# Expert block: one-block groups take their gate, up and down biases from a PSUM preset by the scalar engine, as two-block groups already do

A Trainium2 kernel in raw Bass, reviewed for correctness before it was run.

## The reference

~~~python
import jax, jax.numpy as jnp
from jax import lax
import numpy as np
D_MODEL = 1024
BATCH = 1
SEQ = 1024
DEPTH = 1
CHUNK = 64
Q_BLOCK = 2 * CHUNK
D_MIX = D_MODEL
ATTN_HEADS = 8
HEAD_DIM = 64
D_ATTN = ATTN_HEADS * HEAD_DIM
D_CONV = D_MIX - D_ATTN
CONV_WIDTH = 3
N_EXPERTS = 32
TOP_K = 4
D_EXPERT = D_MODEL
SWIGLU_LIMIT = 7.0
SWIGLU_ALPHA = 1.702
MOE_BLOCK = 128
N_MOD = 6
EPS = 1e-6
SPLITS = (D_ATTN, 2 * D_ATTN, 3 * D_ATTN, 3 * D_ATTN + ATTN_HEADS,
          3 * D_ATTN + ATTN_HEADS + D_CONV, 3 * D_ATTN + ATTN_HEADS + 2 * D_CONV)
D_IN_PROJ = 3 * D_ATTN + ATTN_HEADS + 3 * D_CONV
kernel_name = "hybrid_fox_shortconv_moe_adaln"
def rms_norm(x, w):
    xf = x.astype(jnp.float32)
    y = xf * lax.rsqrt(jnp.mean(xf * xf, axis=-1, keepdims=True) + EPS)
    return (y * w.astype(jnp.float32)).astype(x.dtype)
def forgetting_attention(q, k, v, log_f):
    s_len = q.shape[2]
    cum = jnp.cumsum(log_f, axis=-1)
    scale = HEAD_DIM ** -0.5
    outs = []
    for i in range(s_len // Q_BLOCK):
        q0, q1 = i * Q_BLOCK, (i + 1) * Q_BLOCK
        s = jnp.einsum('bhqd,bhkd->bhqk', q[:, :, q0:q1], k[:, :, :q1],
                       preferred_element_type=jnp.float32) * scale
        s = s + cum[:, :, q0:q1, None] - cum[:, :, None, :q1]
        q_pos = q0 + jnp.arange(Q_BLOCK)
        k_pos = jnp.arange(q1)
        s = jnp.where(k_pos[None, :] <= q_pos[:, None], s, -jnp.inf)
        p = jax.nn.softmax(s, axis=-1)
        outs.append(jnp.einsum('bhqk,bhkd->bhqd', p.astype(v.dtype), v[:, :, :q1]))
    return jnp.concatenate(outs, axis=2)
def causal_short_conv(u, w):
    s_len = u.shape[1]
    up = jnp.pad(u, ((0, 0), (CONV_WIDTH - 1, 0), (0, 0)))
    y = w[0] * up[:, 0:s_len]
    for j in range(1, CONV_WIDTH):
        y = y + w[j] * up[:, j:j + s_len]
    return y
def moe_ffn(h, w_router, b_router, w_gate_up, b_gate_up, w_down, b_down):
    bsz, s_len, d = h.shape
    t = bsz * s_len
    hf = h.reshape(t, d)
    logits = jnp.einsum('td,de->te', hf, w_router, preferred_element_type=jnp.float32) \
        + b_router.astype(jnp.float32)
    top_logits, top_idx = lax.top_k(logits, TOP_K)
    top_w = jax.nn.softmax(top_logits, axis=-1)
    n_assign = t * TOP_K
    flat_e = top_idx.reshape(n_assign)
    order = jnp.argsort(flat_e)
    sorted_e = flat_e[order]
    sorted_tok = (order // TOP_K).astype(jnp.int32)
    sorted_w = top_w.reshape(n_assign)[order]
    counts = jnp.bincount(flat_e, length=N_EXPERTS)
    padded = (counts + MOE_BLOCK - 1) // MOE_BLOCK * MOE_BLOCK
    pad_end = jnp.cumsum(padded)
    pad_start = pad_end - padded
    start = jnp.cumsum(counts) - counts
    dest = pad_start[sorted_e] + (jnp.arange(n_assign) - start[sorted_e])
    n_blocks = -(-n_assign // MOE_BLOCK) + N_EXPERTS
    n_rows = n_blocks * MOE_BLOCK
    row_tok = jnp.zeros((n_rows,), jnp.int32).at[dest].set(sorted_tok)
    row_w = jnp.zeros((n_rows,), jnp.float32).at[dest].set(sorted_w)
    block_e = jnp.minimum(
        jnp.searchsorted(pad_end, jnp.arange(n_blocks) * MOE_BLOCK, side='right'), N_EXPERTS - 1)
    xb = hf[row_tok].reshape(n_blocks, MOE_BLOCK, d)
    def expert_block(args):
        xe, e = args
        gu = xe @ w_gate_up[e] + b_gate_up[e]
        gate, up = jnp.split(gu, 2, axis=-1)
        gate = jnp.minimum(gate, SWIGLU_LIMIT)
        up = jnp.clip(up, -SWIGLU_LIMIT, SWIGLU_LIMIT)
        act = gate * jax.nn.sigmoid(SWIGLU_ALPHA * gate) * (up + 1)
        return act @ w_down[e] + b_down[e]
    yb = lax.map(expert_block, (xb, block_e))
    y_rows = yb.reshape(n_rows, d) * row_w[:, None].astype(yb.dtype)
    return jnp.zeros_like(hf).at[row_tok].add(y_rows).reshape(bsz, s_len, d)
def setup_inputs(seed: int = 0) -> dict:
    key = jax.random.key(seed)
    ks = jax.random.split(key, 20)
    L, D = DEPTH, D_MODEL
    nrm = jax.random.normal
    return {
        "x": nrm(ks[0], (BATCH, SEQ, D), jnp.float32),
        "c": nrm(ks[1], (BATCH, D), jnp.float32),
        "w_ada": nrm(ks[2], (L, D, N_MOD * D), jnp.float32) * (0.5 * D ** -0.5),
        "b_ada": nrm(ks[3], (L, N_MOD * D), jnp.float32) * 0.01,
        "norm1_w": 1.0 + 0.1 * nrm(ks[4], (L, D), jnp.float32),
        "w_in": nrm(ks[5], (L, D, D_IN_PROJ), jnp.float32) * D ** -0.5,
        "b_forget": 3.0 + 0.5 * nrm(ks[6], (L, ATTN_HEADS), jnp.float32),
        "q_norm_w": 1.0 + 0.1 * nrm(ks[7], (L, HEAD_DIM), jnp.float32),
        "k_norm_w": 1.0 + 0.1 * nrm(ks[8], (L, HEAD_DIM), jnp.float32),
        "conv_w": nrm(ks[9], (L, CONV_WIDTH, D_CONV), jnp.float32) * CONV_WIDTH ** -0.5,
        "attn_out_norm_w": 1.0 + 0.1 * nrm(ks[10], (L, D_ATTN), jnp.float32),
        "conv_out_norm_w": 1.0 + 0.1 * nrm(ks[11], (L, D_CONV), jnp.float32),
        "w_out": nrm(ks[12], (L, D_MIX, D), jnp.float32) * D_MIX ** -0.5,
        "norm2_w": 1.0 + 0.1 * nrm(ks[13], (L, D), jnp.float32),
        "w_router": nrm(ks[14], (L, D, N_EXPERTS), jnp.float32) * D ** -0.5,
        "b_router": nrm(ks[15], (L, N_EXPERTS), jnp.float32) * 0.01,
        "w_gate_up": nrm(ks[16], (L, N_EXPERTS, D, 2 * D_EXPERT), jnp.float32) * D ** -0.5,
        "b_gate_up": nrm(ks[17], (L, N_EXPERTS, 2 * D_EXPERT), jnp.float32) * 0.01,
        "w_down": nrm(ks[18], (L, N_EXPERTS, D_EXPERT, D), jnp.float32) * D_EXPERT ** -0.5,
        "b_down": nrm(ks[19], (L, N_EXPERTS, D), jnp.float32) * 0.01,
    }
def reference(x, c, w_ada, b_ada, norm1_w, w_in, b_forget, q_norm_w, k_norm_w, conv_w,
              attn_out_norm_w, conv_out_norm_w, w_out, norm2_w, w_router, b_router,
              w_gate_up, b_gate_up, w_down, b_down):
    bsz, s_len, _ = x.shape
    def to_heads(t):
        return t.reshape(bsz, s_len, ATTN_HEADS, HEAD_DIM).transpose(0, 2, 1, 3)
    for l in range(DEPTH):
        mod = jnp.einsum('bd,de->be', jax.nn.silu(c), w_ada[l]) + b_ada[l]
        sh1, sc1, g1, sh2, sc2, g2 = jnp.split(mod[:, None, :], N_MOD, axis=-1)
        h = rms_norm(x, norm1_w[l]) * (1 + sc1) + sh1
        proj = h @ w_in[l]
        q, k, v, f_logit, gb, gc, u = jnp.split(proj, SPLITS, axis=-1)
        qh = rms_norm(to_heads(q), q_norm_w[l])
        kh = rms_norm(to_heads(k), k_norm_w[l])
        vh = to_heads(v)
        log_f = jax.nn.log_sigmoid((f_logit + b_forget[l]).astype(jnp.float32)).transpose(0, 2, 1)
        attn = forgetting_attention(qh, kh, vh, log_f)
        attn = attn.transpose(0, 2, 1, 3).reshape(bsz, s_len, D_ATTN)
        conv = gb * causal_short_conv(gc * u, conv_w[l])
        mixed = jnp.concatenate([rms_norm(attn, attn_out_norm_w[l]),
                                 rms_norm(conv, conv_out_norm_w[l])], axis=-1)
        x = x + g1 * (mixed @ w_out[l])
        h2 = rms_norm(x, norm2_w[l]) * (1 + sc2) + sh2
        x = x + g2 * moe_ffn(h2, w_router[l], b_router[l], w_gate_up[l], b_gate_up[l],
                             w_down[l], b_down[l])
    return x
_drawn_inputs = setup_inputs
def setup_inputs(seed=0):
    import zlib
    import numpy as np
    out = dict(_drawn_inputs(seed))
    spreads = {}
    factors = {'b_ada': 3.027,
     'q_norm_w': 3.563,
     'k_norm_w': 3.945,
     'b_router': 6.101,
     'b_gate_up': 29.273,
     'b_down': 35.677}
    for name, (base, spread) in spreads.items():
        noise = np.random.default_rng([zlib.crc32(name.encode()), seed]).standard_normal(out[name].shape)
        drawn = base * np.exp(spread * noise) if base else spread * noise
        out[name] = __import__('jax').numpy.asarray(drawn.astype(out[name].dtype))
    for name, factor in factors.items():
        out[name] = (out[name] * factor).astype(out[name].dtype)
    return out
~~~

## The kernel before

This version passed the check below.

Parts that the change does not touch are left out, as marked.

~~~python
import math
from contextlib import ExitStack
import concourse.bass as bass
from concourse import mybir
ALU = mybir.AluOpType
ACT = mybir.ActivationFunctionType
AX_X = mybir.AxisListType.X
F32 = mybir.dt.float32
F32R = mybir.dt.float32r
BF16 = mybir.dt.bfloat16
I32 = mybir.dt.int32
U32 = mybir.dt.uint32
P = 128
EPS = 1e-6
PAD = 128
NEG = -(2.0 ** 100)
class Chain:
    def __init__(self, eng, sem, start=0):
        self.eng, self.sem, self.start, self.n = eng, sem, start, 0
    def link(self, ins):
        ins.then_inc(self.sem, 1)
        self.n += 1
        self.eng.wait_ge(self.sem, self.start + self.n)
class Shared:
    def semaphores(self, nc):
        self.stages.append([])
        def sem(name):
            self.stages[-1].append(nc.alloc_semaphore(name=name))
# ... lines 29 to 35 left out
def shared(nc, ctx, a, out):
# ... lines 37 to 46 left out
    def sb(name, shape, dt, stack=ctx):
        return stack.enter_context(nc.sbuf_tensor(name, shape, dt))
    s.sb = sb
    dram = lambda name, shape, dt: nc.dram_tensor(name, shape, dt).ap()
# ... lines 51 to 69 left out
    s.psum = ctx.enter_context(nc.psum_tensor("psum", [P, 8, 512], F32))
    return s
def project_block(nc, s, a):
    T, D, NT, KT, CT, H, HD, HALF = s.T, s.D, s.NT, s.KT, s.CT, s.H, s.HD, s.HALF
    SW = 256
    PIECE = 2
    NP = KT // PIECE
    psum = s.psum
    DA, DC = s.DA, s.DC
    AW = 512
    NADA = 2 * 2 * D // AW
    AQ = AW // P
# ... lines 82 to 101 left out
    ON_ACT = ("q", "k", "gc")
# ... lines 103 to 105 left out
    with ExitStack() as ctx:
        def sb(name, shape, dt, stack=ctx):
            return stack.enter_context(nc.sbuf_tensor(name, shape, dt))
# ... lines 109 to 142 left out
        s.modacc = s.until_mixed.enter_context(nc.sbuf_tensor("modacc", [P, 4 * D], F32, side="right"))
# ... lines 144 to 171 left out
        NQK, NV = len(qk_units), len(v_units)
# ... lines 173 to 202 left out
        with nc.Block() as block:
# ... lines 204 to 323 left out
            def _(act):
# ... lines 325 to 328 left out
                act.wait_ge(c_in, 16)
                nc.scalar.activation(ce[:, 0:KT], cT[:, :], ACT.Exp, scale=-1.0).then_inc(csilu_e, 1)
                for i in range(NT):
                    act.wait_ge(x_in[i // 4], 16)
# ... lines 333 to 336 left out
                    if i % 4 == 3:
                        act.wait_ge(squares, i + 1)
                        act.wait_ge(consts, 1)
                        nc.scalar.activation(rs[:, i - 3:i + 1], ss[:, i - 3:i + 1], ACT.Sqrt, bias=s.eps[:, :],
                                             scale=1.0 / D).then_inc(xrs_ok, 1)
                act.wait_ge(rs_ok, 2)
                for i in range(NT // 2, NT):
                    nc.scalar.activation(xin[:, i, :], xin[:, i, :], ACT.Copy,
                                         scale=rs[:, NT + i:NT + i + 1]).then_inc(xnorm2, 1)
                def split_hi(j, pieces=range(NP)):
                    w = slabs[j][2]
# ... lines 348 to 350 left out
                    for q in pieces:
                        nc.scalar.activation(whi[j % 2][:, PIECE * q:PIECE * (q + 1), 0:w],
                                             raw[j % 2][:, PIECE * q:PIECE * (q + 1), 0:w],
                                             ACT.Copy).then_inc(whi_ok, 1)
                for u in range(2):
                    for kt in range(KT):
                        n = KT * u + kt
                        made, count = modulated(n)
                        if made is h32_act:
# ... lines 360 to 363 left out
                            nc.scalar.activation(h32[n % 2][:, :], psum[:, 5 + n % 3, :], ACT.Identity,
                                                 bias=shift1[:, kt:kt + 1], scale=gain1[:, kt:kt + 1]).then_inc(h32_act, 1)
                        if kt % PIECE == 0 and u == 0:
                            split_hi(0, [kt // PIECE])
                        act.wait_ge(made, count)
                        nc.scalar.activation(hhi[:, kt, u * HALF:(u + 1) * HALF], h32[n % 2][:, :],
                                             ACT.Copy).then_inc(hhi_ok, 1)
                        if kt % PIECE == 1 and u == 1:
                            split_hi(1, [kt // PIECE])
                        if u == 1 and kt in (1, 2):
                            act.wait_ge(unit_mm, kt)
                            nc.scalar.activation(qraw[kt - 1][:, :], psum[:, kt - 1, :], ACT.Copy).then_inc(ev_act, 1)
                def root(k, bank):
                    if k >= 2:
                        act.wait_ge(qn_ok, k - 1)
                    nc.scalar.activation(rstd[k % 2][:, :], psum[:, bank + k % 2, :], ACT.Sqrt,
                                         bias=s.eps[:, :]).then_inc(rstd_ok, 1)
                def q_hi(k):
                    act.wait_ge(qn_ok, k + 1)
                    if k >= 2:
                        act.wait_ge(q_st[k % 2], 32 * (k // 2))
                    else:
                        act.wait_ge(nolist_st, 32)
                    nc.scalar.activation(qhi[k % 2][:, :], stage[k % 2][:, :], ACT.Copy).then_inc(qhi_ok, 1)
                k = m = 0
                for n, (j, kind, ct, h, tile) in enumerate(units):
# ... lines 390 to 393 left out
                    if kind in "qk":
                        if k >= 2:
                            act.wait_ge(qn_ok, k - 1)
                            nc.scalar.activation(qraw[k % 2][:, :], src, ACT.Copy).then_inc(ev_act, 1)
                        k += 1
                    elif kind == "v":
                        if m >= 2:
                            act.wait_ge(v_st[m % 2], 16 * (m // 2))
                        nc.scalar.activation(vst[m % 2][:, :, 0, :], src[:, 0:SW].rearrange("p (g n) -> p g n", n=HD),
                                             ACT.Copy).then_inc(vhi_ok, 1)
                        m += 1
                    elif kind == "gc":
                        act.wait_ge(squares, NT)
                        nc.scalar.activation(s.convn[:, tile, h * HALF:(h + 1) * HALF], src,
                                             ACT.Copy).then_inc(ev_act, 1)
                    elif kind == "f":
                        act.wait_ge(fz_ok, 3 * h + 3)
                        nc.scalar.activation(fe[:, :], fa[:, :], ACT.Exp, scale=-1.0).then_inc(fe_ok, 1)
                        act.wait_ge(fe_ok, 2 * h + 1)
                        nc.scalar.activation(fa[:, :], fe[:, :], ACT.Ln, bias=1.0).then_inc(fe_ok, 1)
                    if n and units[n - 1][1] in "qk":
                        act.wait_ge(ms_mm, n)
# ... lines 416 to 643 left out
def attention_block(nc, s, a):
    T, D, NT, KT, H, HD = s.T, s.D, s.NT, s.KT, s.H, s.HD
    psum = s.psum
    QB = 4
    NU = H * NT // QB
    chunks = [(u, kt) for u in range(NU) for kt in range(QB * (u % 2 + 1))]
    NCH = len(chunks)
    BLOCKS = H * NT
    R = 4
    TB, OB = 4, 7
# ... lines 654 to 681 left out
    PW = 2 * D
    NPIECE = 2 * KT
    with ExitStack() as ctx:
        def sb(name, shape, dt):
            return ctx.enter_context(nc.sbuf_tensor(name, shape, dt))
# ... lines 687 to 707 left out
        def scores_bank(n):
            L = (n % NT + 1) * P
            return psum[:, 2 * (n % 2):2 * (n % 2) + 2, :].rearrange("p b n -> p (b n)")[:, 0:L]
        with nc.Block() as block:
# ... lines 712 to 759 left out
            def _(act):
                def exp(n):
# ... lines 762 to 767 left out
                    nc.scalar.activation(probs(n)[:, 0:(i + 1) * P], scores_bank(n), ACT.Exp, bias=mn[:, n:n + 1],
                                         scale=-1.0, accum_out=rsum[:, n:n + 1]).then_inc(exp_ok, 1)
                def copy_out(u):
                    act.wait_ge(pv_mm, through(u))
                    if u >= 2:
                        act.wait_ge(fold_mm, u - 1)
                    nc.scalar.activation(outT[u % 2][:, :], psum[:, OB, :], ACT.Copy).then_inc(outT_ok, 1)
                for n in early:
                    exp(n)
                for c in range(NCH):
# ... lines 778 to 781 left out
                    nc.scalar.activation(pthi[c % R][:, 0:w], psum[:, TB + at_ring["chunk", c] % 3, 0:w],
                                         ACT.Copy).then_inc(pthi_ok, 1)
                    if copied(c) is not None:
                        copy_out(copied(c))
# ... lines 786 to 828 left out
            def _(pe):
# ... lines 830 to 834 left out
                def scores(n):
                    h, i = n // NT, n % NT
                    g = h % 2
                    if i == 0:
                        loaded = (h + 1) // 2
                        if loaded:
                            pe.wait_ge(qk_in[g], 96 * loaded)
                            pe.wait_ge(ext_in[g], 32 * loaded)
                    if n >= 2:
                        pe.wait_ge(exp_ok, n - 1)
                    L = (i + 1) * P
# ... lines 846 to 903 left out
def mixer_block(nc, s, a):
    T, D, NT, KT, CT, E, K4 = s.T, s.D, s.NT, s.KT, s.CT, s.E, s.TOPK
    psum = s.psum
    SL = 512
    NS = D // SL
    PIECE = 2
    NP = KT // PIECE
    with ExitStack() as ctx:
        def sb(name, shape, dt):
            return ctx.enter_context(nc.sbuf_tensor(name, shape, dt))
# ... lines 914 to 916 left out
        PARTS = (2, 3, 0, 1)
# ... lines 918 to 968 left out
        CHOOSE, PLACE = 6, 4
# ... lines 970 to 986 left out
        with nc.Block() as block:
# ... lines 988 to 1056 left out
            def _(act):
                def mean_square(i, b):
# ... lines 1059 to 1063 left out
                    nc.scalar.activation(st[b][:, 1:2], st[b][:, 0:1], ACT.Sqrt, bias=s.eps[:, :],
                                         scale=1.0 / s.DA).then_inc(ars_ok, 1)
                    if not isinstance(i, int) or i:
                        conv_hi(i, b)
                def conv_hi(i, b):
                    act.wait_ge(cn_ok, i + 1)
                    nc.scalar.activation(cthi[b][:, :, :], s.convn[:, :, bass.ds(i * P, P)], ACT.Copy).then_inc(athi_ok, 1)
                def attention_hi(i, b):
                    act.wait_ge(at_mm, i + 1)
                    nc.scalar.activation(athi[b][:, :], psum[:, 4, :], ACT.Copy).then_inc(athi_ok, 1)
                def h2(i, b):
                    if last(i):
                        act.wait_ge(h2_half, 1)
                        nc.scalar.activation(h2T[b][:, 0:KT // 2, :].rearrange("p k n -> p (k n)"), psum[:, 5, :],
                                             ACT.Copy).then_inc(h2_half_ok, 1)
                    act.wait_ge(h2_mm, i + 1)
                    if last(i):
                        nc.scalar.activation(h2T[b][:, KT // 2:, :].rearrange("p k n -> p (k n)"), psum[:, 6, :],
                                             ACT.Copy).then_inc(h2_ok, 1)
                        return
                    nc.scalar.activation(h2T[b][:, :, :].rearrange("p k n -> p (k n)"),
                                         psum[:, 5:7, :].rearrange("p b n -> p (b n)"), ACT.Copy).then_inc(h2_ok, 1)
                def last_square(i, b):
                    act.wait_ge(x1_half, 1)
# ... lines 1088 to 1096 left out
                    nc.scalar.activation(st[b][:, 4:5], st[b][:, 7:8], ACT.Sqrt, bias=st[b][:, 6:7],
                                         scale=1.0 / D).then_inc(xrs_ok, 1)
                def x1_square(i, b):
                    if last(i):
# ... lines 1101 to 1106 left out
                    nc.scalar.activation(st[b][:, 4:5], st[b][:, 3:4], ACT.Sqrt, bias=s.eps[:, :],
                                         scale=1.0 / D).then_inc(xrs_ok, 1)
                def step(t, b):
                    if there(t + 1):
# ... lines 1111 to 1117 left out
                def spread(n, dst, bank):
                    act.wait_ge(bc_mm, n)
                    nc.scalar.activation(dst[:, :], psum[:, bank:bank + 2, :].rearrange("p b n -> p (b n)"),
                                         ACT.Copy).then_inc(bc_ok, 1)
                conv_hi(0, 0)
                mean_square(0, 0)
                spread(1, gate1, 2)
                attention_hi(0, 0)
                for q in PARTS:
                    part = slice(PIECE * q, PIECE * (q + 1))
                    act.wait_ge(w_in[q], 16)
                    nc.scalar.activation(whi[1][:, part, :], s.slab[:, part, :], ACT.Copy).then_inc(whi_ok, 1)
                mean_square(1, 1)
                spread(3, shift2, 2)
# ... lines 1132 to 1321 left out
            def _(pe):
# ... lines 1323 to 1395 left out
                def positions(i, b):
                    pe.wait_ge(sel_ok, i + 1)
                    nc.tensor.matmul(psum[:, 7, 64:64 + E], tri[:, :], sel[b][:, :], start=True, stop=False)
                    nc.tensor.matmul(psum[:, 7, 64:64 + E], ones_bf[:, :], sel_before[:, :],
                                     start=False, stop=True).then_inc(pos_mm, 1)
                def step(t, b):
                    if there(t):
# ... lines 1403 to 1434 left out
def expert_block(nc, s, a, out):
    T, D, KT, E = s.T, s.D, s.KT, s.E
    psum = s.psum
    F = a["w_down"].shape[2]
    SL, HB = 512, P // 2
    ROWS = (P, HB)
    HELD = ((slice(0, P),), (slice(0, HB), slice(HB, P)))
    PARTS = (16, 32)
    GU, DN = 2 * F // SL, D // SL
    NRAW, NW = 6, 4
    KH = KT // 2
    LIMIT, ALPHA = 7.0, 1.702
    CAP = LIMIT / (1.0 + math.exp(-ALPHA * LIMIT))
    HALVES = [(j, h) for j in range(GU) for h in range(2)] + [(GU + j, h) for h in range(2) for j in range(DN)]
    NH = len(HALVES)
    LEAD = 3
    assert GU == 4 and DN == 2 and NH % NRAW == 0 and NH % NW == 0 and F == D
    with ExitStack() as ctx:
        def sb(name, shape, dt):
            return ctx.enter_context(nc.sbuf_tensor(name, shape, dt))
# ... lines 1455 to 1505 left out
        BIAS_STEP = {0: 1, 1: 2, 3: 3, 5: 4, 7: 5}
        PER_GROUP = consumed(NH - 1, 1)
        RAW_CRED, UP_CRED, Y_CRED, DN_CRED = 2 * NRAW, 4, 2 * DN, 2 * DN
        PRE_CRED, PRE = 1, 2 * (GU + DN - 1)
        ST_CRED = 16
        W_CRED = PER_GROUP - consumed(NH - NW - 1, 1)
        def wait_for_slot(eng, g, n, q):
# ... lines 1513 to 1516 left out
            elif j < GU:
                eng.wait_ge(gu_mm, 2 * GU * was + 2 * (j + 1))
            else:
                eng.wait_ge(dn_mm, DN_CRED + 2 * DN * was + 2 * (j - GU + 1))
        def groups(eng, body, wants_two=True):
            with eng.Fori(0, E) as e:
                gs = eng.value_load(s.table[0:1, 0, bass.ds(e, 1)], min_val=0, max_val=2 * E)
                ge = eng.value_load(s.table[0:1, 0, bass.ds(e + 1, 1)], min_val=1, max_val=2 * E)
                two_at = eng.value_load(s.table[0:1, 1, bass.ds(e, 1)], min_val=0, max_val=2 * E)
                with eng.Fori(gs, ge) as g:
                    if not wants_two:
                        body(e, gs, g, 1)
                    else:
                        with eng.If(g + 1 > two_at):
                            body(e, gs, g, 2)
                        with eng.Else():
                            body(e, gs, g, 1)
        def groups_ahead(eng, body):
            start, end, two_at, next_end, next_two = (eng.alloc_register(f"next_group_{n}") for n in range(5))
            def read_next(e):
# ... lines 1537 to 1551 left out
        def bias_at(j):
            return (j % 2) * F + (j // 2) * SL if j < GU else 2 * F + (j - GU) * SL
        def slot_row(eng, e, gs, g, b):
            row = nc.s_assert_within(
                e * T + (g - gs) * P + b * P, 0, E * T - P,
                skip_runtime_bounds_check_because="an expert has at most T tokens: its groups end within T rows")
            return eng.snap(row)
        def total(eng):
# ... lines 1560 to 1562 left out
        with nc.Block() as block:
            @block.sync
            def _(sp):
                gu = a["w_gate_up"][0].rearrange("e (h k p) n -> e h p k n", p=P, h=2)
                dn = a["w_down"][0].rearrange("e (h k p) n -> e h p k n", p=P, h=2)
                def vacated(g, n):
                    sp.wait_ge(wlo_ok, 2 * NH * g + 2 * n + 2)
                def load(e, g, n):
                    j, h = HALVES[n]
                    vacated(g, n)
                    if j < GU:
                        at = (j % 2) * F + (j // 2) * SL
                        src = gu[bass.ds(e, 1), h, :, :, at:at + SL]
                    else:
                        at = (j - GU) * SL
                        src = dn[bass.ds(e, 1), h, :, :, at:at + SL]
                    sp.dma_start(raw[n % NRAW], src.rearrange("e p k n -> (e p) k n")).then_inc(raw_in[n % NRAW], 16)
                for rows in (slice(0, E), slice(E, 2 * E)):
                    sp.dma_start(braw[rows, 0:2 * F], a["b_gate_up"][0]).then_inc(b_in, 16)
                    sp.dma_start(braw[rows, 2 * F:], a["b_down"][0]).then_inc(b_in, 16)
                def body(e, gs, g, blocks):
                    with sp.If(g > 0):
                        for n in range(4):
                            load(e, g, n)
                    for n in range(4, NH):
                        if n == NRAW:
                            with sp.If(g > 0):
                                bias(e, g, blocks)
                        load(e, g, n)
                def bias(e, g, blocks):
                    sp.wait_ge(preset, PRE_CRED + PRE * g)
                    if blocks == 1:
                        sp.sem_inc(bias_in, 32)
                    else:
                        load_bias(e)
                def load_bias(e):
                    for at, src in ((SL, a["b_gate_up"][0, :, SL:]), (2 * F, a["b_down"][0])):
                        width = src.shape[1]
                        sp.dma_start(bias_rows[:, at:at + width], src[bass.ds(e, 1), :].broadcast_to([P, width])
                                     ).then_inc(bias_in, 16)
                sp.sem_inc(wlo_ok, RAW_CRED)
                for i in range(2):
                    sp.sem_inc(raw_in[i], 16)
                sp.wait_ge(xg_in[0], 16)
                load(0, 0, 2)
                load_bias(0)
                load(0, 0, 3)
                sp.wait_ge(bhl_ok, 2)
                groups(sp, body)
                g = total(sp)
                for n in range(LEAD):
                    vacated(g, n)
                    sp.sem_inc(raw_in[n], 16)
            @block.gpsimd
            def _(pool):
                own = Chain(pool, pool_own)
                for b in range(2):
                    for n, rows in enumerate(HELD[b]):
                        pool.dma_start(entry[b][rows, :], s.list_d[b * P:b * P + ROWS[b], n:n + 4]).then_inc(entry_in[b], 16)
                def fetch(b, e, gs, g, real):
                    if not real:
                        pool.dma_start(entry[b][0:ROWS[b], :], s.list_d[0:ROWS[b], 0:4]).then_inc(entry_in[b], PARTS[b])
                        return
                    at = slot_row(pool, e, gs, g, b)
                    for n, rows in enumerate(HELD[b]):
                        pool.dma_start(entry[b][rows, :], s.list_d[bass.ds(at, ROWS[b]), n:n + 4]).then_inc(entry_in[b], 16)
                def gather(b, g, real):
                    pool.wait_ge(entry_in[b], PARTS[b] * (g + 1))
                    s.settle(pool)
                    if real:
                        src, index = (s.xn_d, entry[0][:, 0:1]) if b == 0 else (xn_halves, entry[1][:, 3:4])
                        pool.indirect_dma_start(out=xg[b][:, :], out_offset=None, in_=src[:, :],
                                                in_offset=bass.IndirectOffsetOnAxis(ap=index, axis=0)
# ... lines 1636 to 1642 left out
                def store(g):
                    pool.wait_ge(y_ok, Y_CRED + 2 * DN * g)
                    def scatter(b):
                        pool.indirect_dma_start(out=s.out,
                                                out_offset=bass.IndirectOffsetOnAxis(ap=dest[b][:, :], axis=0),
                                                in_=yst[b][:, :], in_offset=None, compute_op=ALU.add,
                                                bounds_check=T - 1, oob_is_err=False).then_inc(y_st[b], 16)
                    s.settle(pool)
                    scatter(0)
# ... lines 1652 to 1684 left out
                LINKS = 7
                def body(e, gs, g, blocks):
                    own = Chain(pool, pool_own, start + LINKS * g)
                    with pool.If(g > 0):
# ... lines 1689 to 1722 left out
            def _(act):
                def split(g, n):
                    act.wait_ge(raw_in[n % NRAW], 32 * g + 16 * (n // NRAW) + 16)
                    for q in range(2):
                        part = slice(2 * q, 2 * q + 2)
                        wait_for_slot(act, g, n, q)
                        nc.scalar.activation(whi[n % NW][:, part, :], raw[n % NRAW][:, part, :],
                                             ACT.Copy).then_inc(whi_ok, 1)
                def xt(count):
                    for h in range(2):
                        act.wait_ge(xt_mm[0], 2 * (count - 1) + h + 1)
                        nc.scalar.activation(xthi[:, KH * h:KH * (h + 1), :].rearrange("p k n -> p (k n)"),
                                             psum[:, 6 + h, :], ACT.Copy).then_inc(xthi_ok[0], 1)
                def xt_two(count):
                    act.wait_ge(xt_mm[1], 2 * count)
                    nc.scalar.activation(folded(xt2[:, :, 0:HB]), unfolded(psum[:, 6, :]), ACT.Copy).then_inc(xthi_ok[1], 2)
                def gated(g, i, b, sh):
                    if b == 0:
                        act.wait_ge(gu_mm, 2 * GU * g + 2 * (2 * i) + (b + 1) * sh)
                        gate = psum[:, 2 * ((2 * i) % 3), :]
                    else:
                        act.wait_ge(gate_sum, 2 * g + i + 1)
                        gate = gate_two[:, :]
                    nc.scalar.activation(sg[b][:, :], gate, ACT.Gelu_apprx_sigmoid).then_inc(sg_ok, sh)
                def low_rows(to, j):
                    return nc.scalar.activation(to, psum[HB:P, 2 * (j % 3) + 1, :], ACT.Copy)
                def gate_rows(g, i):
                    act.wait_ge(gu_mm, 2 * GU * g + 2 * (2 * i) + 2)
                    low_rows(gate_two[:, :], 2 * i).then_inc(gate_low, 1)
                def up_rows(g, i):
                    act.wait_ge(gu_mm, 2 * GU * g + 2 * (2 * i + 1) + 2)
                    low_rows(up_two[:, :], 2 * i + 1).then_inc(up_low, 1)
                def y_rows(g, jd):
                    act.wait_ge(dn_mm, DN_CRED + 2 * DN * g + 2 * jd + 2)
                    low_rows(y_two[jd][:, :], GU + jd).then_inc(y_low, 1)
                def turned(g, i, b, sh):
                    act.wait_ge(at_mm, pair_count(g, i, b, sh))
                    if b == 0:
                        nc.scalar.activation(athi[:, 4 * i:4 * i + 4, :].rearrange("p k n -> p (k n)"),
                                             psum[:, 6, :], ACT.Copy).then_inc(athi_ok, sh)
                    else:
                        nc.scalar.activation(folded(at2[:, 4 * i:4 * i + 4, 0:HB]),
                                             unfolded(psum[:, 7, 0:SL // 2]), ACT.Copy).then_inc(athi_ok, sh)
                def bias_first(g, j):
                    if j == 1:
                        act.wait_ge(bias_in, 32 * (g + 1))
                    if j in (1, 2):
                        act.wait_ge(y_ok, 2 * DN * g + 2 * j)
                    if j == 4:
                        act.wait_ge(up_ok, UP_CRED + pair_count(g, 0, 1, 1))
                    one = 1.0 if j < GU and j % 2 else 0.0
                    for b, share in enumerate((1.0, 0.5)):
                        nc.scalar.activation(psum[:, 2 * (j % 3) + b, :], bias_rows[:, bias_at(j):bias_at(j) + SL],
                                             ACT.Copy, bias=one * share, scale=share).then_inc(preset, 1)
                def body(e, g, blocks, read_next):
                    sh = 2 // blocks
                    if blocks == 2:
                        xt_two(g + 1)
                    else:
                        act.sem_inc(preset, PRE)
                        act.sem_inc(xthi_ok[1], 2)
                        for copied in (gate_low, up_low):
                            act.sem_inc(copied, 2)
                    for n in range(NH):
                        if n == 6:
                            for b in range(blocks):
                                turned(g, 0, b, sh)
                        if n in (2, 6):
                            gated(g, n // 4, 0, sh)
                            if blocks == 2:
                                gate_rows(g, n // 4)
                                gated(g, n // 4, 1, sh)
                        if n in (4, 8) and blocks == 2:
                            up_rows(g, n // 4 - 1)
                        if n == 9:
                            for b in range(blocks):
                                turned(g, 1, b, sh)
                        if n == 5:
                            read_next(e)
                        if blocks == 2 and n in BIAS_STEP:
                            bias_first(g, BIAS_STEP[n])
                        if n == 10:
                            xt(g + 2)
                        if n == 11:
                            if blocks == 2:
                                y_rows(g, 0)
                            else:
                                act.sem_inc(y_low, 2)
                        if n + LEAD < NH:
                            split(g, n + LEAD)
                        else:
                            split(g + 1, n + LEAD - NH)
                    if blocks == 2:
                        y_rows(g, 1)
                nc.scalar.activation(sg[0][:, 0:1], s.eps[:, :], ACT.Gelu_apprx_sigmoid).then_inc(bhi_ok, 1)
                act.sem_inc(y_ok, Y_CRED)
                act.sem_inc(preset, PRE_CRED)
                split(0, 0)
                split(0, 1)
                act.wait_ge(b_in, 16 * 4)
                nc.scalar.activation(bhl[0:2 * E, 0:SL], braw[0:2 * E, 0:SL], ACT.Copy).then_inc(bhi_ok, 1)
                xt(1)
                act.wait_ge(bup_ok, 1)
                nc.scalar.activation(bhl[0:2 * E, SL:], braw[0:2 * E, SL:], ACT.Copy).then_inc(bhi_ok, 1)
                split(0, 2)
                groups_ahead(act, body)
            @block.vector
            def _(dve):
# ... lines 1831 to 1853 left out
                def clipped(g, i, b, sh):
                    dve.wait_ge(gu_mm, 2 * GU * g + 2 * (2 * i + 1) + (b + 1) * sh)
                    if b == 0:
                        value = psum[:, 2 * ((2 * i + 1) % 3), :]
# ... lines 1858 to 1887 left out
                def output(g, jd, b, sh):
                    dve.wait_ge(dn_mm, DN_CRED + 2 * DN * g + 2 * jd + (b + 1) * sh)
                    dve.wait_ge(y_st[b], ST_CRED + 16 * (g + 1))
                    dve.wait_ge(roww_ok, g + 1)
# ... lines 1892 to 1894 left out
                    else:
                        dve.wait_ge(y_low, 2 * g + jd + 1)
                        both_halves(y_two[jd][:, :], GU + jd).then_inc(y_sum, 1)
                        dve.wait_ge(y_sum, 2 * g + jd + 1)
                        value = y_two[jd][:, :]
                    nc.vector.scalar_tensor_tensor(yst[b][:, cols], value, roww[b][:, 0:1],
                                                   s.gate2[0:ROWS[b], cols], ALU.mult, ALU.mult).then_inc(y_ok, sh)
                def body(e, g, blocks, read_next):
                    sh = 2 // blocks
                    dve.wait_ge(pick_free, g + 1)
                    nc.vector.tensor_scalar(pick[:, :], rowe[:, :], colf[:, bass.ds(e, 1)], None,
                                            ALU.is_equal).then_inc(pick_ok, 1)
# ... lines 1907 to 1952 left out
                dve.wait_ge(consts, 1)
                groups_ahead(dve, body)
            @block.tensor
            def _(pe):
                pe.sem_inc(w_free, W_CRED)
                pe.sem_inc(dn_mm, DN_CRED)
                pe.sem_inc(pick_free, 1)
                def xt(b, count):
                    pe.wait_ge(xg_in[b], 16 * count)
                    for k in range(KT // len(HELD[b])):
                        mm = nc.tensor.transpose(turned_x[:, k, :], xg[b][:, k * P:(k + 1) * P], s.ident[:, :])
                        if k % KH == KH - 1:
                            mm.then_inc(xt_mm[b], b + 1)
                def turn(g, i, b, sh):
                    pe.wait_ge(act_ok, pair_count(g, i, b, sh))
                    for t in range(4 // len(HELD[b])):
                        mm = nc.tensor.transpose(psum[:, 6 + b, t * P:(t + 1) * P], act_t[b][:, t * P:(t + 1) * P],
                                                 s.ident[:, :])
                    mm.then_inc(at_mm, sh)
                def vacated(g, j, b, sh):
                    if j == 0:
                        pe.wait_ge(up_ok, UP_CRED + 4 * g)
                    elif j in (1, 2):
                        pe.wait_ge(y_ok, 2 * DN * g + 2 * j)
                    elif j == 3:
                        pe.wait_ge(sg_ok, pair_count(g, 0, b, sh))
                    elif j == 4:
                        pe.wait_ge(up_ok, UP_CRED + pair_count(g, 0, b, sh))
                    else:
                        pe.wait_ge(sg_ok, pair_count(g, 1, b, sh))
                def half(g, n, b, sh, blocks):
                    j, h = HALVES[n]
                    to = psum[:, 2 * (j % 3) + b, :]
                    loaded = blocks == 2 and j > 0
                    if h == 0 and loaded:
                        pe.wait_ge(preset, PRE_CRED + PRE * g + 2 * (j - 1) + b + 1)
                    elif h == 0:
                        vacated(g, j, b, sh)
                    if j == 0:
                        pe.wait_ge(xt_ok[b], 2 * (g + 1))
                    if j >= GU:
                        pe.wait_ge(at_ok, pair_count(g, h, b, sh))
                    def bias(last):
                        at = bias_at(j)
                        if b == 0 and j < 2:
                            pe.wait_ge(bhl_ok, j + 1)
                        mm = nc.tensor.matmul(to[0:ROWS[b], :], pick[:, 0:ROWS[b]], bhl[:, at:at + SL], start=False, stop=last)
                        if j == (GU + DN - 1 if blocks == 1 else 0) and b == blocks - 1:
                            mm.then_inc(pick_free, 1)
                        return mm
                    closes = h == 1 and j == 0 and b == 0
                    if h == 1 and not closes and not loaded:
                        bias(False)
                    if b == 0:
                        hi, lo = (xthi, xtlo) if j < GU else (athi, atlo)
                        products = ((hi, whi), (hi, wlo), (lo, whi))
                    else:
                        hilo = xt2 if j < GU else at2
                        products = ((hilo, whi), (hilo, wlo))
                    for k in range(KH):
                        if b == 0 and k % 2 == 0:
                            pe.wait_ge(wlo_ok, RAW_CRED + 2 * NH * g + 2 * n + k // 2 + 1)
                        for q, (m_, w_) in enumerate(products):
                            mm = nc.tensor.matmul(to, m_[:, KH * h + k, :], w_[n % NW][:, k, :],
                                                  start=(h == 0 and k == 0 and q == 0 and not loaded),
                                                  stop=(h == 1 and k == KH - 1 and q == len(products) - 1 and not closes),
                                                  skip_group_check=loaded)
                        if b == blocks - 1 and k % 2 == 1 and counted(n, k // 2):
                            mm.then_inc(w_free, 1)
                    if closes:
                        pe.wait_ge(pick_ok, g + 1)
                        mm = bias(True)
                    if h == 1:
                        mm.then_inc(gu_mm if j < GU else dn_mm, sh)
                def body(e, gs, g, blocks):
                    sh = 2 // blocks
                    if blocks == 2:
                        pe.wait_ge(xt_ok[0], 2 * (g + 1))
                        xt(1, g + 1)
                    else:
                        pe.sem_inc(xt_mm[1], 2)
                    for b in range(blocks):
                        half(g, 0, b, sh, blocks)
                        half(g, 1, b, sh, blocks)
                    for n in range(2, NH):
                        if n == 6:
                            for b in range(blocks):
                                turn(g, 0, b, sh)
                        if n == 9:
                            for b in range(blocks):
                                turn(g, 1, b, sh)
                        if n == 10:
# ... lines 2045 to 2050 left out
                xt(0, 1)
                groups(pe, body)
def build(nc, arrays, out):
    with ExitStack() as ctx:
# ... lines 2055 to 2071 left out
_INS = ['x', 'c', 'w_ada', 'b_ada', 'norm1_w', 'w_in', 'b_forget', 'q_norm_w', 'k_norm_w', 'conv_w',
        'attn_out_norm_w', 'conv_out_norm_w', 'w_out', 'norm2_w', 'w_router', 'b_router',
        'w_gate_up', 'b_gate_up', 'w_down', 'b_down']
_OUTS = [((1, 1024, 1024), 'float32')]
def kernel(**inputs):
# ... lines 2077 to 2082 left out
    for name in _INS:
        v = _np.ascontiguousarray(inputs[name])
        arrays[f"in_{name}_dram"] = v
        args[name] = nc.dram_tensor(f"in_{name}_dram", v.shape, _mybir.dt.from_np(v.dtype), kind="ExternalInput").ap()
    (shape, dtype), = _OUTS
    out = nc.dram_tensor("out_0_dram", shape, _mybir.dt.from_np(_np.dtype(dtype)), kind="ExternalOutput").ap()
# ... lines 2089 to 2092 left out
~~~

## The change

Two-block groups already have ScalarE write the bias into each PSUM bank before the weight products accumulate onto it, so no bias matmul is needed for `j > 0`. The change extends this to one-block groups, where only the first bank of each pair is preset, with full share and an increment of two. SyncE then loads the bias rows for every group and no longer needs a two-way body. TensorE drops five bias matmuls per one-block group and releases `pick` on the first product of half 2.

~~~diff
--- before.py
+++ after.py
@@ -1586,16 +1586,13 @@
                             load(e, g, n)
                     for n in range(4, NH):
                         if n == NRAW:
                             with sp.If(g > 0):
-                                bias(e, g, blocks)
+                                bias(e, g)
                         load(e, g, n)
-                def bias(e, g, blocks):
+                def bias(e, g):
                     sp.wait_ge(preset, PRE_CRED + PRE * g)
-                    if blocks == 1:
-                        sp.sem_inc(bias_in, 32)
-                    else:
-                        load_bias(e)
+                    load_bias(e)
                 def load_bias(e):
                     for at, src in ((SL, a["b_gate_up"][0, :, SL:]), (2 * F, a["b_down"][0])):
                         width = src.shape[1]
                         sp.dma_start(bias_rows[:, at:at + width], src[bass.ds(e, 1), :].broadcast_to([P, width])
@@ -1607,9 +1604,9 @@
                 load(0, 0, 2)
                 load_bias(0)
                 load(0, 0, 3)
                 sp.wait_ge(bhl_ok, 2)
-                groups(sp, body)
+                groups(sp, body, wants_two=False)
                 g = total(sp)
                 for n in range(LEAD):
                     vacated(g, n)
                     sp.sem_inc(raw_in[n], 16)
@@ -1762,25 +1759,24 @@
                                              psum[:, 6, :], ACT.Copy).then_inc(athi_ok, sh)
                     else:
                         nc.scalar.activation(folded(at2[:, 4 * i:4 * i + 4, 0:HB]),
                                              unfolded(psum[:, 7, 0:SL // 2]), ACT.Copy).then_inc(athi_ok, sh)
-                def bias_first(g, j):
+                def bias_first(g, j, blocks):
                     if j == 1:
                         act.wait_ge(bias_in, 32 * (g + 1))
                     if j in (1, 2):
                         act.wait_ge(y_ok, 2 * DN * g + 2 * j)
                     if j == 4:
                         act.wait_ge(up_ok, UP_CRED + pair_count(g, 0, 1, 1))
                     one = 1.0 if j < GU and j % 2 else 0.0
-                    for b, share in enumerate((1.0, 0.5)):
+                    for b, share in enumerate((1.0, 0.5)[:blocks]):
                         nc.scalar.activation(psum[:, 2 * (j % 3) + b, :], bias_rows[:, bias_at(j):bias_at(j) + SL],
-                                             ACT.Copy, bias=one * share, scale=share).then_inc(preset, 1)
+                                             ACT.Copy, bias=one * share, scale=share).then_inc(preset, 2 // blocks)
                 def body(e, g, blocks, read_next):
                     sh = 2 // blocks
                     if blocks == 2:
                         xt_two(g + 1)
                     else:
-                        act.sem_inc(preset, PRE)
                         act.sem_inc(xthi_ok[1], 2)
                         for copied in (gate_low, up_low):
                             act.sem_inc(copied, 2)
                     for n in range(NH):
@@ -1798,10 +1794,10 @@
                             for b in range(blocks):
                                 turned(g, 1, b, sh)
                         if n == 5:
                             read_next(e)
-                        if blocks == 2 and n in BIAS_STEP:
-                            bias_first(g, BIAS_STEP[n])
+                        if n in BIAS_STEP:
+                            bias_first(g, BIAS_STEP[n], blocks)
                         if n == 10:
                             xt(g + 2)
                         if n == 11:
                             if blocks == 2:
@@ -1982,11 +1978,11 @@
                         pe.wait_ge(sg_ok, pair_count(g, 1, b, sh))
                 def half(g, n, b, sh, blocks):
                     j, h = HALVES[n]
                     to = psum[:, 2 * (j % 3) + b, :]
-                    loaded = blocks == 2 and j > 0
+                    loaded = j > 0
                     if h == 0 and loaded:
-                        pe.wait_ge(preset, PRE_CRED + PRE * g + 2 * (j - 1) + b + 1)
+                        pe.wait_ge(preset, PRE_CRED + PRE * g + 2 * (j - 1) + (b + 1) * sh)
                     elif h == 0:
                         vacated(g, j, b, sh)
                     if j == 0:
                         pe.wait_ge(xt_ok[b], 2 * (g + 1))
@@ -1996,9 +1992,9 @@
                         at = bias_at(j)
                         if b == 0 and j < 2:
                             pe.wait_ge(bhl_ok, j + 1)
                         mm = nc.tensor.matmul(to[0:ROWS[b], :], pick[:, 0:ROWS[b]], bhl[:, at:at + SL], start=False, stop=last)
-                        if j == (GU + DN - 1 if blocks == 1 else 0) and b == blocks - 1:
+                        if b == 1:
                             mm.then_inc(pick_free, 1)
                         return mm
                     closes = h == 1 and j == 0 and b == 0
                     if h == 1 and not closes and not loaded:
@@ -2016,8 +2012,10 @@
                             mm = nc.tensor.matmul(to, m_[:, KH * h + k, :], w_[n % NW][:, k, :],
                                                   start=(h == 0 and k == 0 and q == 0 and not loaded),
                                                   stop=(h == 1 and k == KH - 1 and q == len(products) - 1 and not closes),
                                                   skip_group_check=loaded)
+                            if blocks == 1 and n == 2 and k == 0 and q == 0:
+                                mm.then_inc(pick_free, 1)
                         if b == blocks - 1 and k % 2 == 1 and counted(n, k // 2):
                             mm.then_inc(w_free, 1)
                     if closes:
                         pe.wait_ge(pick_ok, g + 1)
~~~

## The check

The check is the build for the chip, then a run in the instruction-level simulator with its race detector on. The run must end, and the outputs must be finite and agree with the reference within bounds. The ways it can end:

A. it passes
B. a data race: two accesses to the same memory (SBUF, PSUM or DRAM) that nothing orders, a PSUM bank conflict among them
C. a semaphore race: a wait that different increments can meet, or an increment or clear that is not ordered with a wait and can change what the wait sees
D. deadlock or hang: instructions wait on each other for ever, whether the build finds the cycle, the simulator stops, or the run times out
E. NaN or inf turns up in an output or on the way
F. wrong values: finite, but they differ from the reference by more than the check allows
G. a read of memory that was never written or still holds another tile's data, or an access out of bounds
H. the build refuses the kernel: no space, an operand or instruction that the hardware rules do not allow, or a check of the builder such as low-precision accumulation
I. the chip stops the program with an error

## The review, before the run

**`preset` counts.** `PRE` is 2*(4+2-1) = 10.
- A two-block group gives 5 steps x 2 writes x 1. A one-block group gives 5 x 1 x `2 // blocks` = 10, and the old `act.sem_inc(preset, PRE)` is gone.
- TensorE waits for `1 + 10g + 2(j-1) + (b+1)*sh`. With `sh` = 2 and `b` = 0 this is exactly the value after step `j`.
- SyncE waits for `1 + 10g`, which means every preset of group g-1 has read `bias_rows`. The DMA therefore cannot overwrite rows in use.

**`bias_in`.** Two DMAs of 16 per group match `32 * (g + 1)`. Group g+1's pair is issued only after group g's presets, which follow that wait. Increments of two groups never mix. Group 0 is covered by `load_bias(0)`, and `If(g > 0)` skips the second load.

**`pick_free`.** One increment per group is needed.
- Two blocks: `bias` runs only for `j == 0`, and its `b == 1` call increments.
- One block: the only call is `bias(True)`, whose matmul already carries `gu_mm`. The increment sits on half 2, `k == 0`, `q == 0`, after the read of `pick`. Matmuls finish in order.
- `w_free` goes on odd `k`, so that matmul has no second increment.

**Bank reuse, one block.**
- j=1, bank 2: the last reader is `output(g-1, 0)`. `y_ok >= 4g+2` equals credit 4 + 4(g-1) + 2.
- j=2, bank 4: `y_ok >= 4g+4` covers `output(g-1, 1)`.
- j=4, bank 2: the reader is `clipped(g, 0)`. The count uses `pair_count(g, 0, 1, 1)`. The other waits imply 4g + 2i + (b+1)*sh, so it equals the one-block `(g, 0, 0, 2)`.
- j=3, bank 0, and j=5, bank 4: there is no wait. The only one-block reader is `gated`, earlier on the same ScalarE queue (n=2 before n=3, n=6 before n=7). `gated` has itself waited for `gu_mm`. This is a write after a read on an in-order engine. Two-block groups also had a `gate_sum` round trip between the two, so this pair is newly bare.

**Deadlock.** ScalarE now blocks at n=0 and n=1 on `y_ok` and `bias_in` before `split(g, 3)` and `split(g, 4)`.
- The outputs of g-1 need halves of g-1 and, queued before them on VectorE, halves 0 to 2 of g, all split by then.
- SyncE reaches `bias` after loads 0 to 5 of group g, which need low parts up to (g-1, 11).
- At n=5 the `up_ok` wait needs half 3, split at n=0. It also needs VectorE to clip before blocking on half 8. Part of the VectorE body is not shown, but two-block groups impose the same order.

**Values.** `(1.0, 0.5)[:blocks]` gives share 1.0. The `+1` for `up` comes from `one`, because `bias_rows` holds raw DRAM values. `load_bias` starts at column `SL`, and `j == 0` still uses `bhl`. Dropping the `bhl_ok >= 2` wait on TensorE is safe because it now reads only `bhl[:, 0:SL]`.

**Least trusted: the written bits.** The Trainium skill's PSUM page says ScalarE writes leave `has_written` alone, and a matmul without `first_mm` overwrites where the bit is clear. Banks 2 and 4 now never see `start=True` in the expert loop.
- Group 0, j=1 and j=2, therefore depends on bits left before the loop.
- In the mixer, bank 2 last held full-width broadcast or projection results, as far as the code shows.
- Bank 4 held attention results (`psum[:, 4, :]`), probably four packed transposes. If each cleared the bank, and no later matmul before the loop set the bits again, up to 384 columns would lose their gate bias for expert 0's first group.
- The passing version had the same exposure where group 0 has two blocks. Banks 3 and 5 at j=1 and j=2 are used only by `b == 1`, always with `start=False`. Bank 5 held the h2 result in the mixer, in the same form as bank 4.
- About 128 tokens per expert makes two-block groups practically certain, so that path ran and passed. This argues that bank 4 is sound too, though the mixer's matmuls are not shown.

**Build.** `skip_group_check=loaded` covers the new unopened groups. `groups(..., wants_two=False)` calls `body(e, gs, g, 1)`, which fits the signature.

Chances: A 0.76, B 0.06, C 0.02, D 0.05, E 0.01, F 0.07, G 0.01, H 0.01, I 0.01.

Forecast: A

## The result

The version failed with a data race.

~~~text
RaceCondition: Single-core race (core 0)
WRITE(psum) without proper synchronization with prior op READ(psum) which is Activation instruction #490, but this WRITE is only synchronized with Activation instructions through #483.
Prior Instruction I-7850 : ACT Activation out=[dt.float32@d_sg0_set:[[512, 128], [1, 512]]] in=[dt.float32@psum_set:[[4096, 128], [1, 512]], 0, 1, 0] func=ActivationFunctionType.Gelu_apprx_sigmoid  update:S[d_sg_ok]+=2
Current Instruction I-7858 : ACT Activation out=[dt.float32@psum_set:[[4096, 128], [1, 512]]] in=[dt.float32@d_bias_rows_set+1536:[[3072, 128], [1, 512]], 1, 1, 0] func=ActivationFunctionType.Copy  update:S[d_preset]+=2
~~~

## The repair

A later version passed the same check. Against the failing version:

~~~diff
--- before.py
+++ after.py
@@ -1761,18 +1761,20 @@
                         nc.scalar.activation(folded(at2[:, 4 * i:4 * i + 4, 0:HB]),
                                              unfolded(psum[:, 7, 0:SL // 2]), ACT.Copy).then_inc(athi_ok, sh)
                 def bias_first(g, j, blocks):
                     if j == 1:
                         act.wait_ge(bias_in, 32 * (g + 1))
                     if j in (1, 2):
                         act.wait_ge(y_ok, 2 * DN * g + 2 * j)
                     if j == 4:
                         act.wait_ge(up_ok, UP_CRED + pair_count(g, 0, 1, 1))
+                    if j in (3, 5):
+                        act.wait_ge(sg_ok, pair_count(g, j // 4, 1, 1))
                     one = 1.0 if j < GU and j % 2 else 0.0
                     for b, share in enumerate((1.0, 0.5)[:blocks]):
                         nc.scalar.activation(psum[:, 2 * (j % 3) + b, :], bias_rows[:, bias_at(j):bias_at(j) + SL],
                                              ACT.Copy, bias=one * share, scale=share).then_inc(preset, 2 // blocks)
                 def body(e, g, blocks, read_next):
                     sh = 2 // blocks
                     if blocks == 2:
                         xt_two(g + 1)
                     else:
~~~

## Why

**The pair of accesses.** Both instructions run on ScalarE and both touch PSUM bank 0.

- The earlier one is `Gelu_apprx_sigmoid`, reading `psum` at offset 0, writing `sg0`, with `S[d_sg_ok]+=2`. It is `gated(g, 0, 0, sh)` at `n == 2`, where the gate is `psum[:, 2 * ((2 * i) % 3), :]` with `i` = 0. The increment of 2 is `sh = 2 // blocks`, so this is a one-block group.
- The later one is a `Copy` from `bias_rows` at element 1536, with `S[d_preset]+=2`. `bias_at(3)` is (3 % 2) * 1024 + (3 // 2) * 512 = 1536. It is therefore `bias_first(g, 3, 1)`, which `BIAS_STEP` puts at `n == 3`, and its target is bank 2 * (3 % 3) = 0.

**Why nothing orders them.** Between the two, in code order, ScalarE issues only `split(g, 5)`. Its waits concern `raw_in` and the slot held by an earlier half; no progress on those needs the Gelu to have finished. `bias_first` has waits for `j == 1`, `j in (1, 2)` and `j == 4`, and none for `j` 3 or 5. ScalarE therefore has proof of its own work only through #483, while the Gelu is #490. The checker does not accept program order on ScalarE as proof that the Gelu's read is complete.

**How the change exposed it.** In the old version a one-block group had `loaded` false for every `j`, so TensorE called `vacated`, whose `j == 3` branch waits `sg_ok` at `pair_count(g, 0, b, sh)` and whose last branch waits for `sg_ok` at `pair_count(g, 1, b, sh)` for `j` 5. Setting `loaded = j > 0` drops those waits, and the bank's first writer becomes ScalarE.

The two-block path lacked the same two waits in `bias_first` but was covered by a wait elsewhere. There `gate_rows` follows the first Gelu on ScalarE, and `gated` with `b == 1` then waits for `gate_sum`, a count that VectorE presumably raises after its own wait on `gate_low`; those lines are left out, but the printed `y_low` and `y_sum` work that way. That trip through another engine orders the earlier Gelu as well, since the checker counts an engine's instructions through a number. With `blocks == 1`, `gate_low` is simply incremented and no such trip happens.

**The repair.** Both added lines matter:

`if j in (3, 5):`
`act.wait_ge(sg_ok, pair_count(g, j // 4, 1, 1))`

The index `j // 4` is 0 for `j` = 3 and 1 for `j` = 5, which selects the gate that last used bank 0 or bank 4. The other waits imply that `pair_count(g, i, b, sh)` is 4g + 2i + (b + 1) * sh, so the targets are 4g + 2 and 4g + 4. A one-block group reaches each by one increment of 2, a two-block group by two increments of 1. The increments come from ScalarE instructions already issued, so the wait cannot block for ever.

This is a real ordering and not a silenced check: the increment is attached to the Gelu and fires at its completion. The diff contains no unrelated line. The pass also shows that the rest of the change, including the `preset`, `bias_in` and `pick_free` counts, is acceptable to the check.

**Not settled.** The report names only the `j` = 3 pair. The `j` = 5 pair (bank 4, Gelu at `n == 6`, preset at `n == 7`) has the same shape, but a version with only the `j` = 3 wait was not run. Which group raised the error, and which wait supplied #483, cannot be read from the message.

## On a chip

Harm on a chip is not shown: the pair is a write after a read on ScalarE with the two copies of `split(g, 5)` between them, and the Trainium skill's PSUM page calls that engine's queue strict FIFO. The skill's page on VectorE perf modes measures stale data without a semaphore only for a read after a write, so whether this pair could go wrong on silicon rests on nothing shown. What is certain is that the checker demands an ordering here.

## The review in hindsight

The review found the exact place and then closed it: "This is a write after a read on an in-order engine." It had even written that "this pair is newly bare". What it assumed without checking is that issue order on ScalarE counts as synchronization for the race detector.

The kernel itself gave a hint against that. In the `f` branch of `project_block`, ScalarE runs `act.wait_ge(fe_ok, 2 * h + 1)` between its own `Exp` and its own `Ln`, and `Chain` exists to make an engine wait on its own instructions. The `Ln` also reads what the `Exp` wrote, so this is a hint and not a proof for a write after a read.

The review's own list by `j` had shown the hole. `vacated` has a wait for each `j` from 0 to 5, and `bias_first` replaces it for `j` 1 to 5 with waits only for 1, 2 and 4. Having seen that the two-block path had a `gate_sum` round trip there, the review took queue order as its replacement without asking whether the detector does.

It then named the written bits as least trusted and gave B a chance of 0.06. The semaphore counts, the deadlock reasoning and the written-bits conclusion are consistent with the repaired version passing.

## What to carry to other kernels

When a buffer's first writer moves to another engine, list every wait the old writer held and find its replacement, case by case. Where the last reader is a compute instruction of the same engine as the new writer, this check does not take program order as a replacement: a wait that shows the reader complete, such as one on its completion count, or an explicit drain is needed. When a path is reused for a case that skips part of it, check whether the skipped part was providing order as a side effect.
